# A change to a kernel

A Trainium2 kernel in raw Bass. Each change is traced through the code before it is run; then its result is given, and at the end why.

## The inputs

From the reference program:

~~~python
D_MODEL = 1024
BATCH = 1
SEQ = 512
DEPTH = 2
N_EVEN = (DEPTH + 1) // 2
N_ODD = DEPTH // 2
POOL_WINDOWS = (2, 4, 8, 16)
POOL_GROUPS = 4
POOL_WIDTH = D_MODEL // 2
POOL_GDIM = POOL_WIDTH // POOL_GROUPS
SGU_GROUPS = 4
SGU_WIDTH = D_MODEL // 2
SGU_GDIM = SGU_WIDTH // SGU_GROUPS
SGU_CHUNK = 128
EVEN_IN = POOL_WIDTH + 2 * SGU_WIDTH
EVEN_MIX = POOL_WIDTH + SGU_WIDTH
NSA_HEADS = 8
NSA_KV_GROUPS = 2
NSA_HPG = NSA_HEADS // NSA_KV_GROUPS
NSA_HEAD_DIM = 64
NSA_WIDTH = NSA_HEADS * NSA_HEAD_DIM
NSA_KV_WIDTH = NSA_KV_GROUPS * NSA_HEAD_DIM
CMP_BLOCK = 32
CMP_STRIDE = 16
CMP_HIDDEN = 128
SEL_BLOCK = 64
SEL_TOPK = 16
WINDOW = 512
Q_BLOCK = 128
FORCE_SCORE = 1.0e4
ROPE_THETA = 500000.0
ROPE_DIM = NSA_HEAD_DIM // 4
RET_HEADS = 4
RET_HEAD_DIM = 128
RET_WIDTH = RET_HEADS * RET_HEAD_DIM
RET_CHUNK = 128
RET_THETA = 10000.0
ODD_IN = NSA_WIDTH + 6 * NSA_KV_WIDTH + 3 * NSA_HEADS + 4 * RET_WIDTH
ODD_MIX = NSA_WIDTH + RET_WIDTH
NEG_INF = -1.0e30
SEG = 128
def setup_inputs(seed=0):
    out = dict(first_inputs(seed))
    for name, value in second_inputs(seed + 1).items():
        if name != "x":
            out[name + "_2"] = value
    return out
def setup_inputs(seed=0):
    import zlib
    import numpy as np
    out = dict(_drawn_inputs(seed))
    spreads = {}
    factors = {'ev_sgu_ln_b': 4.5,
     'od_cmp_k_pos': 8.0,
     'attn_norm_2': 3.878,
     'out_norm_dil_2': 5.611,
     'out_norm_fox_2': 5.974,
     'ffn_norm_2': 7.216,
     'b_router_group_2': 8.0,
     'b_router_expert_2': 8.0,
     'final_norm_2': 2.728}
    for name, (base, spread) in spreads.items():
        noise = np.random.default_rng([zlib.crc32(name.encode()), seed]).standard_normal(out[name].shape)
        drawn = base * np.exp(spread * noise) if base else spread * noise
        out[name] = __import__('jax').numpy.asarray(drawn.astype(out[name].dtype))
    for name, factor in factors.items():
        out[name] = (out[name] * factor).astype(out[name].dtype)
    return out
~~~

## The kernel

This version passes the check below. Parts that the changes do not touch are left out, as marked.

~~~python
import numpy as np
from contextlib import ExitStack
import concourse.bass as bass
from concourse import mybir
fp32 = mybir.dt.float32
fp32r = mybir.dt.float32r
bf16 = mybir.dt.bfloat16
i32 = mybir.dt.int32
ALU = mybir.AluOpType
ACT = mybir.ActivationFunctionType
AX = mybir.AxisListType
P = 128
D = 1024
T = 512
MT = T // P
KT = D // P
# ... lines 17 to 21 left out
DH = 64
NH = 8
# ... lines 24 to 35 left out
QC, KC_, VC_, KS_, VS_, KW_, VW_, GT_ = 0, 512, 640, 768, 896, 1024, 1152, 1280
RQ_, RK_, RV_, RG_ = 1304, 1816, 2328, 2840
QA_, KA_, VA_, QF_, KF_, VF_, FP_ = 0, 512, 1024, 1536, 2048, 2560, 3072
TW = 640
class Chain:
    def __init__(self, eng, sem, base=0):
        self.eng, self.sem, self.n = eng, sem, base
# ... lines 43 to 47 left out
def program(nc, a, out):
    h2_dram = nc.dram_tensor("h2_rows", [T, D], fp32).ap()
    slot_dram = nc.dram_tensor("expert_rows", [NB * HB, D], fp32).ap()
    bias_dram = nc.dram_tensor("distance_bias", [NH, TW], fp32).ap()
    ctx = ExitStack()
    with ctx:
        def sb(name, shape, dt=fp32):
            return ctx.enter_context(nc.sbuf_tensor(name, shape, dt))
        def sem(name):
            return ctx.enter_context(nc.semaphore(name))
# ... lines 58 to 61 left out
        OPS_R = nc.alloc_sbuf_tensor_at("OPS_R", [P, 2 * KT, T], fp32r, offset=OPS_AT)
# ... lines 63 to 65 left out
        HTH, HTL = OPS_R[:, 0:KT], OPS_R[:, KT:2 * KT]
        BIAS = OPS[:, KT:KT + NH]
        X = sb("X", [P, MT, D])
        Y = sb("Y", [P, MT, D])
        Z = sb("Z", [P, MT * OD])
        ST_AT = -(-nc.sbuf_base // 32) * 32
        sb("st_area", [P, 2112])
        ST = nc.alloc_sbuf_tensor_at("ST", [P, 2112], fp32, offset=ST_AT)
        ST_R = nc.alloc_sbuf_tensor_at("ST_R", [P, 2112], fp32r, offset=ST_AT)
        WK = sb("WK", [P, 3072])
# ... lines 76 to 78 left out
        SIL = WK[:, 0:1536].rearrange("p (s n) -> p s n", s=3)
        RAW = WK[:, 2048:3072].rearrange("p (s n) -> p s n", s=2)
        GP = sb("GP", [P, 2, D])
        STG = sb("STG", [P, 1056])
        ident = sb("ident", [P, P])
        ones = sb("ones", [P, P])
# ... lines 85 to 89 left out
        gains = sb("gains", [P, 7, KT])
        stat = sb("stat", [P, 64])
        PB = ctx.enter_context(nc.psum_tensor("PB", [P, 8, 512], fp32))
# ... lines 93 to 99 left out
        chunks = []
# ... lines 101 to 112 left out
        def split_chunk(eng, name, n, it=0):
# ... lines 114 to 121 left out
        def split_to(eng, name, n):
            for c in range(split_done[name], min(n, len(chunks))):
                if chunks[c]["words"]:
                    split_chunk(eng, name, c)
            split_done[name] = max(n, split_done[name])
        def wait_split(eng, n, it=0):
            eng.wait_ge(s_wlo, it * 3 + chunks[n]["splits"])
        def parts(n):
            o, w = (n % 3) * WR, chunks[n]["words"]
            return RING_R[:, o + HW:o + HW + w], RING_R[:, o:o + w]
        def product(o, x, w, start, stop):
            nc.tensor.matmul(o, x[0], w[0], start=start, stop=False)
            nc.tensor.matmul(o, x[0], w[1], start=False, stop=False)
            return nc.tensor.matmul(o, x[1], w[0], start=False, stop=stop)
# ... lines 136 to 142 left out
        class Sig:
            def __init__(self, name, total):
                if name not in shared:
                    shared[name] = [sem(name), 0]
                self.sem, self.base = shared[name]
                shared[name][1] += total
            def at(self, v):
                return self.sem, v + self.base
# ... lines 151 to 164 left out
            def squares(self, act, m):
                if self.src_by_tile:
                    act.wait_ge(self.ready[0][m], 16)
                else:
                    act.wait_ge(self.ready[0], self.ready[1](m))
                for i, (c0, c1) in enumerate(self.parts):
                    nc.scalar.activation(SIL[:, 0:2, :].rearrange("p a b -> p (a b)")[:, 0:c1 - c0],
                                         self.src[:, m, c0:c1], ACT.Square,
                                         accum_out=stat[:, 8 * i + m:8 * i + m + 1]).then_inc(self.sq.sem, 1)
                    act.wait_ge(*self.sq.at(m * len(self.parts) + i + 1))
                    nc.scalar.activation(stat[:, 16 + 8 * i + m:17 + 8 * i + m], stat[:, 8 * i + m:8 * i + m + 1],
                                         ACT.Sqrt, bias=stat[:, 60:61], scale=1.0 / (c1 - c0)).then_inc(self.stats.sem, 1)
# ... lines 177 to 189 left out
            def rows_scaled(self, dve, m):
                dve.wait_ge(*self.rec.at(m + 1))
                turned = lambda x: x.rearrange("q (p k) -> q p k", k=KT)
                nc.vector.scalar_tensor_tensor(Y[:, m, :].rearrange("q (k p) -> q p k", k=KT), turned(self.src[:, m, :]),
                                               stat[:, 32 + m:33 + m], turned(self.rows), ALU.mult, ALU.mult
                                               ).then_inc(self.xn.sem, 1)
            def reciprocals(self, dve, m):
                np_ = len(self.parts)
                for i in range(np_):
                    dve.wait_ge(*self.stats.at(m * np_ + i + 1))
                    nc.vector.reciprocal(stat[:, 32 + 8 * i + m:33 + 8 * i + m],
                                         stat[:, 16 + 8 * i + m:17 + 8 * i + m]).then_inc(self.rec.sem, 1)
# ... lines 202 to 339 left out
        class Down:
# ... lines 341 to 363 left out
                def chunk_ready(j):
                    wait_split(pe, self.n0 + j)
                    if self.ffn:
                        pe.wait_ge(*self.xlo.at(j + 1))
                    else:
                        for k in (2 * j, 2 * j + 1):
                            self.ready_k(pe, self.order[k])
                def tile(j, kk, m):
                    wh, wl = [x.rearrange("p (k n) -> p k n", n=D) for x in parts(self.n0 + j)]
                    n, k = 2 * j + kk, self.order[2 * j + kk]
                    for hf in range(2):
                        c, w = slice(m * P, (m + 1) * P), slice(hf * 512, (hf + 1) * 512)
                        t = product(PB[:, 2 * m + hf, :], (HTH[:, k % KT, c], HTL[:, k % KT, c]),
                                    (wh[:, kk, w], wl[:, kk, w]), start=(n == 0), stop=(n == self.nk - 1))
                    return t
# ... lines 379 to 430 left out
            def squares(self, act, m):
                act.wait_ge(*self.mm.at(m + 1))
                nc.scalar.activation(SIL[:, 0:2, :], PB[:, 2 * m:2 * m + 2, :], ACT.Square,
                                     accum_out=stat[:, m:m + 1]).then_inc(self.sq.sem, 1)
                act.wait_ge(*self.sq.at(m + 1))
                nc.scalar.activation(stat[:, 48 + m:49 + m], stat[:, m:m + 1], ACT.Sqrt,
                                     bias=stat[:, 60:61], scale=1.0 / D).then_inc(self.st.sem, 1)
            def added(self, dve, m):
# ... lines 439 to 488 left out
            def rows_act(self, act, norm):
                self.splits(act, "act")
                for m in range(MT):
                    norm.squares(act, m)
            def rows_dve(self, dve, norm):
# ... lines 494 to 515 left out
            def ready(self):
                return self.xr.sem, lambda m: self.xr.base + m + 1
# ... lines 518 to 558 left out
                def tile(it, k):
                    n, last = self.n0 + k, isinstance(it, int) and it * 3 + k == FT - 1
                    wait_split(pe, n, it)
                    pe.wait_ge(*self.hid.at(it * 3 + (k + 1)))
                    w = [x.rearrange("p (t k n) -> p t k n", t=2, k=KT) for x in parts(n)]
                    for t in range(2):
                        for kk in range(KT):
                            x = products(k, t, kk, w, slice(0, T))
                            if last and (t, kk) == (1, 1):
                                x.then_inc(self.rows01.sem, 1)
                        x.then_inc((self.gm if t == 0 else self.um).sem, 1)
# ... lines 570 to 573 left out
                def tile(it, k):
                    act.wait_ge(*self.gm.at(it * 3 + (k + 1)))
                    act.wait_ge(*self.hid.at(it * 3 + (k + 1)))
                    nc.scalar.activation(SIL[:, k, :], PB[:, BANK[k], :], ACT.Silu).then_inc(self.sl.sem, 1)
                    split_chunk(act, "act", self.n0 + k + 2, it)
# ... lines 579 to 584 left out
                def tile(it, k):
                    split_chunk(dve, "dve", self.n0 + k + 2, it)
                    if isinstance(it, int) and it * 3 + k == FT - 1:
                        down.split_hidden(dve, "dve", 0)
                    dve.wait_ge(*self.sl.at(it * 3 + (k + 1)))
                    dve.wait_ge(*self.um.at(it * 3 + (k + 1)))
                    nc.vector.tensor_tensor(Zt[:, bass.ds(it * 3 + k, 1), :].rearrange("p a t -> p (a t)"),
                                            PB[:, BANK[k] + 1, :], SIL[:, k, :], ALU.mult).then_inc(self.hid.sem, 1)
# ... lines 593 to 597 left out
        def wait_gain(eng, r):
            eng.wait_ge(s_gain[r % 2], 16 * (r // 2 + 1))
        def load_gain(eng, r):
            src = gain_rows[r].rearrange("(a n) -> a n", a=1).to_broadcast([P, D])
# ... lines 602 to 685 left out
        def even_act(act):
            act.wait_ge(e_bn, 2 * MT)
            nc.scalar.activation(stat[:, 40:44], bnag[:, :, 1], ACT.Sqrt, bias=stat[:, 61:62], scale=1.0).then_inc(e_sd.sem, 1)
            for g in range(4):
# ... lines 690 to 693 left out
                if g >= 1:
                    act.wait_ge(*e_pm.at(g))
                    nc.scalar.activation(mixed[:, g - 1, :], PB[:, 3 + (g - 1) % 2, :], ACT.Copy,
                                         scale=pscale[:, g - 1:g]).then_inc(e_ya.sem, 1)
# ... lines 698 to 809 left out
        def angles_dve(dve, ch):
            dve.wait_ge(s_od, 16 * 11)
            ang, kk, t1 = [SIL[:, i, 0:MT * 72] for i in range(3)]
# ... lines 813 to 1011 left out
        def cmp_turn(pe, i):
# ... lines 1013 to 1018 left out
            for g in range(2):
                for m in range(MT):
                    rows = Zo[:, m, base + g * DH:base + (g + 1) * DH]
# ... lines 1022 to 1025 left out
        def cmp_blocks(i):
            dve = nc.vector
            dve.wait_ge(s_od, 16 * 11)
            for g in range(2):
                dve.wait_ge(c_t, 2 * i + g + 1)
                src = PB[:, g, 1:T]
# ... lines 1032 to 1071 left out
            def at(*calls):
                def go(pe):
                    for f, x in calls:
                        f(pe, x)
                return go
# ... lines 1077 to 1151 left out
        NSA = [(c, i, r) for c in range(4) for i in range(MT) for r in range(2)]
        NU = len(NSA)
# ... lines 1154 to 1158 left out
        Pc = WK[:, 1024:2048].rearrange("p (a n) -> p a n", a=2)
        PTc = WK[:, 2048:3072].rearrange("p (a n) -> p a n", a=2)
# ... lines 1161 to 1167 left out
        a_s = Sig("attn_scores", NU)
        a_mx = Sig("attn_max", NU)
        a_ex = Sig("attn_exp", 2 * NU)
        a_t = Sig("attn_PT_mm", 2 * NU)
        a_pa = Sig("attn_PT_head0", NU)
# ... lines 1173 to 1180 stand in the diff
            def scores(u):
                c, i, r = NSA[u]
                w = width(u)
                if u >= 2:
                    pe.wait_ge(*a_ex.at(2 * u - 2))
                for a in range(2):
                    h = slice(a * DH, (a + 1) * DH)
# ... lines 1188 to 1192 left out
            def turned(u):
                for a in range(2):
                    pe.wait_ge(*normed_at(u, a))
                    for b in range(width(u) // P):
                        t = nc.tensor.transpose(PB[:, 4 + a, b * P:(b + 1) * P], PRn[u % 2][:, a, b * P:(b + 1) * P], ident[:])
                    t.then_inc(a_t.sem, 1)
# ... lines 1199 to 1205 left out
            def values(u):
# ... lines 1207 to 1213 left out
                nb = width(u) // P
                for b in range(nb):
                    for a in range(2):
                        v0 = (VS_, VW_)[r] + a * DH
# ... lines 1218 to 1270 left out
        def nsa_act(act):
            def exps(u):
# ... lines 1273 to 1275 left out
                for a in range(2):
                    nc.scalar.activation(PRn[u % 2][:, a, 0:width(u)], PB[:, 2 * (u % 2) + a, 0:width(u)], ACT.Exp,
                                         bias=nmax[:, u % 2, a:a + 1],
                                         accum_out=nden[:, u // 2 % 4, u % 2, a:a + 1]).then_inc(a_ex.sem, 1)
            exps(0)
            for u in range(NU):
                if u + 1 < NU:
                    exps(u + 1)
                if u == 1:
                    act.wait_ge(a_cr, 2)
                    nc.scalar.activation(WK[:, 1024:2048], WK[:, 1024:2048], ACT.Exp).then_inc(a_ce, 1)
                if u in CMP_AT:
                    act.wait_ge(a_cs, CMP_AT[u] + 2)
                    nc.scalar.activation(PTc[:, CMP_AT[u], :], PB[:, 7, :], ACT.Copy).then_inc(a_cp, 1)
# ... lines 1290 to 1295 left out
                if u in SPLIT_AT:
                    split_to(act, "act", d_od.n0 + SPLIT_AT[u])
                act.wait_ge(*a_t.at(2 * u + 1))
                w = width(u)
                nc.scalar.activation(PTn[u % 2][:, 0, 0:w], PB[:, 4, 0:w], ACT.Copy).then_inc(a_pa.sem, 1)
            act.wait_ge(*a_o.at(4))
            y_high(act, 3, 7)
        def nsa_dve(dve):
            def maxima(u):
                dve.wait_ge(*a_s.at(u + 1))
                b = 2 * (u % 2)
                nc.vector.tensor_reduce(nmax[:, u % 2, :], PB[:, b:b + 2, 0:width(u)], AX.X, ALU.max, negate=True).then_inc(a_mx.sem, 1)
            def normed(u):
                dve.wait_ge(*a_ex.at(2 * u + 2))
# ... lines 1310 to 1316 stand in the diff
            cs = PB[:, 4:6, :].rearrange("p a (j n) -> p a j n", n=NQ)
            nc.vector.tensor_reduce(cmax[:], cs, AX.X, ALU.max, negate=True).then_inc(a_cr, 1)
            dve.wait_ge(a_cr, 1)
            dve.wait_ge(*t_gn.at(RH))
            nc.vector.tensor_tensor(Pc.rearrange("p a (j n) -> p a j n", n=NQ), cs,
                                    cmax[:].unsqueeze(3).to_broadcast([P, 2, 16, NQ]), ALU.add).then_inc(a_cr, 1)
            for u in range(NU):
                normed(u)
                if u + 2 < NU:
                    maxima(u + 2)
                if u == 2:
                    dve.wait_ge(a_ce, 1)
                    nc.vector.tensor_reduce(cden[:], Pc.rearrange("p a (j n) -> p a j n", n=NQ), AX.X, ALU.add).then_inc(a_cr, 1)
                    dve.wait_ge(a_cr, 3)
                    nc.vector.reciprocal(cden[:], cden[:]).then_inc(a_cr, 1)
# ... lines 1332 to 1338 left out
                if u - 1 in SPLIT_AT:
                    split_to(dve, "dve", d_od.n0 + SPLIT_AT[u - 1])
                dve.wait_ge(*a_t.at(2 * u + 2))
                w = width(u)
                nc.vector.tensor_copy(PTn[u % 2][:, 1, 0:w], PB[:, 5, 0:w]).then_inc(a_pb.sem, 1)
            y_low(dve, 3, 7)
# ... lines 1345 to 1352 stand in the diff
            g = 12 * a + 3 * c + 1 + r
            return eng.tensor_scalar(p, p, nosc[:, u % 4, a:a + 1], gate_s[:, i, g:g + 1], ALU.mult, ALU.mult)
        def nsa_pool(pool):
# ... lines 1356 to 1363 stand in the diff
                    p = Pc[:, a, :].rearrange("p (j n) -> p j n", n=NQ)
                    nc.gpsimd.tensor_tensor(p, p, cden[:, a, :].unsqueeze(2).to_broadcast([P, 16, NQ]), ALU.mult).then_inc(a_cr, 1)
# ... lines 1366 to 1369 left out
        d_od = Down("od_out", KT, a["od_w_out"][0], 2, y_ready, order=Y_SEQ, ready_m=lambda eng, m: eng.wait_ge(*y_lo.at(KT)))
        n4 = Norm("n4", X, d_od.ready(), [(0, D)], gain=3)
        f1 = GateUp("ffn1", n4, a["ffn_w_gate"][1], a["ffn_w_up"][1])
        d_f1 = Down("ffn1_down", FT, a["ffn_w_down"][1], 3, ffn=f1)
        n5 = Norm("n5", X, d_f1.ready(), [(0, D)], gain=4)
        Z2 = Z[:, 0:MT * W2].rearrange("p (m n) -> p m n", m=MT)
        Z2 = Z[:, 0:MT * W2].rearrange("p (m n) -> p m n", m=MT)
        turned_in = lambda base: [Z2[:, m, base:base + 512] for m in range(MT)]
        qk_T = [WK[:, 0:2048].rearrange("p (c t) -> p c t", c=4), turned_in(KA_), turned_in(QA_), turned_in(KF_)]
        kdT, qdT, kfT, qfT = [[t[:, c, :] for c in range(4)] if i == 0 else t for i, t in enumerate(qk_T)]
        T_SETS = [(KA_, kdT, 1.0), (QA_, qdT, 0.125), (KF_, kfT, 1.0), (QF_, qfT, 0.125)]
        PR2 = ST[:, 0:2048].rearrange("p (s a n) -> p s a n", s=2, a=2)
        PT2 = turned_in(QF_)
        PT2 = [[PT2[2 * s + a].rearrange("p (k n) -> p k n", k=4) for a in range(2)] for s in range(2)]
        JUNK = WK[:, 2048:3072]
        rb = sb("rb", [NH * 4, NH])
        bfr = sb("bfr", [NH, 1])
# ... lines 1387 to 1390 left out
        g_dr = sem("forget_dram")
        g_ck = sem("forget_table")
# ... lines 1393 to 1396 left out
        q_mm2 = sem("two_T_mm")
        q_te = {"act": sem("two_T_act"), "dve": sem("two_T_dve")}
# ... lines 1399 to 1405 stand in the diff
        p_2 = Proj("in2", n5, a["w_in_2"][0], FP_, Z2, alt, order=[1, 0, 2, 4, 3, 5], banks=4)
        def forget_split_act():
            nc.scalar.wait_ge(s_2, 16 * 3)
            nc.scalar.wait_ge(b_dr, 16)
            nc.scalar.activation(fp_h, fp_raw, ACT.Copy).then_inc(g_w, 1)
# ... lines 1411 to 1413 left out
        def forget_pe(pe):
            pe.wait_ge(g_w, 2)
            turned_wait(pe, 2)
            wh, wl = [x.rearrange("p (k n) -> p k n", k=KT) for x in (fp_h, fp_l)]
# ... lines 1418 to 1423 left out
        def turn_pe(s):
            def go(pe):
                base = T_SETS[s][0]
                p_2.wait_cols(pe, (1, 2, 4, 5)[s])
# ... lines 1428 to 1436 left out
        def turn_take(s):
            def go(eng):
                base, dst, scale = T_SETS[s]
# ... lines 1440 to 1479 left out
        def bias_dve(dve):
            dve.wait_ge(b_mm, 1)
            for k, (c0, c1) in enumerate(((0, 512), (512, TW))):
                nc.vector.tensor_tensor(brow[:, c0:c1], PB[0:NH, 4 + k, 0:c1 - c0], badd[:, c0:c1], ALU.add).then_inc(b_sb, 1)
        bias_raw = [GP[:].rearrange("p s n -> p (s n)").rearrange("p (h t) -> p h t", h=4), Y[:, :, 512:1024]]
        def load_bias(pool, half):
            src = bass.AP(bias_dram.tensor, half * 4 * TW, [[1, P], [TW, 4], [1, T]])
            pool.dma_start(bias_raw[half], src).then_inc(b_ld, 16)
        TWO = [(f, c, i) for f in range(2) for c in range(4) for i in range(MT)]
        NU2 = len(TWO)
        Y2_AT = {24: 0, 26: 1, 27: 2, 29: 3}
        tmin = sb("two_min", [P, 2, 2])
        tden = sb("two_den", [P, 4, 2])
        t_qk = Sig("attn_scores", NU2)
        t_mx = Sig("attn_max", 2 * NU2)
        t_ex = Sig("attn_exp", 2 * NU2)
# ... lines 1496 to 1522 stand in the diff
                                         start=True, stop=(f == 0))
                if f == 1:
                    for a in range(2):
# ... lines 1526 to 1597 stand in the diff
                                         bias=tmin[:, u % 2, a:a + 1], scale=-1.0,
                                         accum_out=tden[:, u % 4, a:a + 1]).then_inc(t_ex.sem, 1)
            exps(0)
# ... lines 1601 to 1682 stand in the diff
        brt = Zr(36)
        strict = Zr(P)
# ... lines 1685 to 1885 left out
        def load_down(eng, s):
            for b in range(2):
                rows = slice((2 * pair_of[s] + b) * P, (2 * pair_of[s] + b + 1) * P)
                eng.dma_start(moe_d[s % 2][:, b].rearrange("p j n -> p (j n)"), w_rows[2][rows, :]
                              ).then_inc(m_wd[s % 2], 16)
        def moe_sync(sp):
            def load_gate_up(p):
                for b in range(2):
                    rows = slice((2 * p + b) * P, (2 * p + b + 1) * P)
# ... lines 1895 to 2071 left out
        def last_dve(dve):
# ... lines 2073 to 2080 left out
            def normed(m):
                dve.wait_ge(*l_st.at(m + 1))
                nc.vector.reciprocal(stat[:, 32 + m:33 + m], stat[:, 16 + m:17 + m]).then_inc(l_r.sem, 1)
                dve.wait_ge(*l_r.at(m + 1))
                nc.vector.scalar_tensor_tensor(Y[:, m, :], X[:, m, :], stat[:, 32 + m:33 + m], GP[:, 1, :],
                                               ALU.mult, ALU.mult).then_inc(l_y.sem, 1)
# ... lines 2087 to 2091 left out
        def last_act(act):
            nc.scalar.activation(stat[:, 62:63], stat[:, 60:61], ACT.Sqrt)
            for m in range(MT):
                act.wait_ge(*l_a.at(2 * (m + 1)))
                nc.scalar.activation(SIL[:, 0:2, :].rearrange("p a b -> p (a b)"), X[:, m, :], ACT.Square,
                                     accum_out=stat[:, m:m + 1]).then_inc(l_sq.sem, 1)
                act.wait_ge(*l_sq.at(m + 1))
                nc.scalar.activation(stat[:, 16 + m:17 + m], stat[:, m:m + 1], ACT.Sqrt, bias=stat[:, 60:61],
                                     scale=1.0 / D).then_inc(l_st.sem, 1)
# ... lines 2101 to 2104 left out
        def _(sp):
            sp.wait_ge(s_init, 1)
            sp.dma_start(ident[:], a["c_ident"]).then_inc(s_const, 16)
            x_v = a["x"][0].rearrange("(m p) n -> p m n", p=P)
            sp.dma_start(X[:, 0, :], x_v[:, 0, :]).then_inc(s_x[0], 16)
            load_chunk(sp, 0)
            sp.dma_start(X[:, 1, :], x_v[:, 1, :]).then_inc(s_x[1], 16)
            sp.dma_start(X[:, 2, :], x_v[:, 2, :]).then_inc(s_x[2], 16)
            sp.dma_start(X[:, 3, :], x_v[:, 3, :]).then_inc(s_x[3], 16)
            load_chunk(sp, 1)
            load_chunk(sp, 2)
# ... lines 2116 to 2121 stand in the diff
                sp.wait_ge(*l_y.at(m + 1))
                sp.dma_start(out_v[:, m, :], Y[:, m, :]).then_inc(s_out, 16)
            sp.wait_ge(s_out, 16 * MT)
        @block.gpsimd
        def _(pool):
            nc.gpsimd.memset(ones[:], 1.0).then_inc(s_init, 1)
            nc.gpsimd.memset(hidc[:], 0.0).then_inc(c_z, 1)
            nc.gpsimd.memset(zero_b[:], 0.0).then_inc(c_z, 1)
            nc.gpsimd.memset(stat[:, 60:61], 1e-6).then_inc(s_init, 1)
            nc.gpsimd.memset(stat[:, 61:62], 1e-5).then_inc(s_init, 1)
            for i, v in enumerate((a["ln_mix_pre"][0], a["ln_mix_pre"][1], a["ln_ffn_pre"][0], a["ln_ffn_pre"][1],
                                   a["attn_norm_2"][0])):
                pool.dma_start(gains[:, i, :], v.rearrange("(k p) -> p k", p=P), allow_slow_non_contiguous=True
# ... lines 2135 to 2159 left out
            for dst, src in ((bfr[:], a["b_forget_2"].rearrange("a h -> h a")), (rb[:], a["rel_bias_2"]),
                             (ST[:, 2048:2048 + KT * NH].rearrange("p (k n) -> p k n", k=KT),
                              a["w_in_2"][0].rearrange("(k p) n -> p k n", p=P)[:, :, FP_:FP_ + NH])):
                pool.dma_start(dst, src, allow_slow_non_contiguous=True).then_inc(s_2, 16)
            for dst, src in ((ohot, a["c_onehot"]), (badd, a["c_badd"].to_broadcast([NH, TW]))):
                pool.dma_start(dst, src, allow_slow_non_contiguous=True).then_inc(s_2b, 16)
# ... lines 2166 to 2170 left out
            pool.wait_ge(*d_f0.xr.at(MT))
# ... lines 2172 to 2182 left out
            pool.wait_ge(*d_f1.xr.at(MT))
            load_bias(pool, 0)
            pool.wait_ge(*n5.ready_tile(MT - 1))
            load_bias(pool, 1)
# ... lines 2187 to 2200 stand in the diff
                             (brt[:, 4:36], a["b_router_expert_2"].to_broadcast([P, NE])),
                             (strict, a["c_strict"]),
                             (Z[:, o_io:o_io + n_io], a["c_iotas"])):
                pool.dma_start(dst, src, allow_slow_non_contiguous=True).then_inc(s_rc, 16)
            moe_clear(pool)
            for m in range(MT):
                pool.wait_ge(*n6.xn.at(m + 1))
                pool.dma_start(h2_dram[m * P:(m + 1) * P, :], Y[:, m, :]).then_inc(s_h2, 16)
# ... lines 2209 to 2211 left out
        def _(act):
            act.wait_ge(s_init, 3)
            nc.scalar.activation(stat[:, 62:63], stat[:, 60:61], ACT.Sqrt).then_inc(s_init, 1)
# ... lines 2215 to 2223 left out
            n1.squares(act, 3)
            n1.scale(act, 3)
# ... lines 2226 to 2234 left out
            d_od.act(act, n4)
            f1.act(act)
# ... lines 2237 to 2243 stand in the diff
        @block.vector
        def _(dve):
            dve.wait_ge(s_const, 16)
            n1.reciprocals(dve, 0)
            dve.wait_ge(s_gain_n1, 16)
            n1.reciprocals(dve, 1)
            n1.evac(dve, 0)
            split_to(dve, "dve", 1)
            n1.low(dve, 0)
            n1.evac(dve, 1)
            n1.reciprocals(dve, 2)
            n1.low(dve, 1)
            n1.reciprocals(dve, 3)
            n1.evac(dve, 2)
            n1.low(dve, 2)
            n1.evac(dve, 3)
# ... lines 2260 to 2268 left out
            d_od.dve(dve, n4)
            f1.dve(dve, d_f1)
# ... lines 2271 to 2277 stand in the diff
        @block.tensor
        def _(pe):
            pe.wait_ge(s_init, 3)
            pe.wait_ge(s_const, 16)
            n1.turn(pe, 0)
            n1.turn(pe, 1)
            p_ev.pe(pe, {(0, 0, 1): lambda pe: n1.turn(pe, 2), (0, 0, 2): lambda pe: n1.turn(pe, 3)})
# ... lines 2285 to 2291 left out
            d_od.pe(pe, n4)
            f1.pe(pe, d_od)
# ... lines 2294 to 2300 stand in the diff
    f = np.float32
    p, c = np.arange(P)[:, None], np.arange(P)[None, :]
# ... lines 2303 to 2349 left out
~~~

## The check

Each version is built for the chip and then run in the instruction-level simulator with its race detector on. The run must end, and the outputs must be finite and agree with the reference within bounds. A version can fail by a data race, a semaphore race, a deadlock, NaN or inf, wrong values, a read of memory that it has not written, or a refusal by the build. The simulator fills memory that was never written with NaN and refuses most reads of bytes that still belong to an earlier tile.

## Change 1, to the kernel above

~~~diff
--- before.py
+++ after.py
@@ -1173,8 +1173,8 @@
         a_pb = Sig("attn_PT_head1", NU)
         a_o = Sig("attn_out_mm", 4)
         a_r = Sig("attn_scale", NU)
-        a_n0 = sem("attn_rows_head0")
-        a_n1 = sem("attn_rows_head1")
+        a_n0 = Sig("attn_rows_head0", NU // 2)
+        a_n1 = Sig("attn_rows_head1", NU + NU // 2)
         def width(u):
             return (NSA[u][1] + 1) * P
         def nsa_pe(pe):
@@ -1310,7 +1310,7 @@
                 nc.vector.reciprocal(nosc[:, u % 4, 0:2], nden[:, u // 2 % 4, u % 2, :]).then_inc(a_r.sem, 1)
                 dve.wait_ge(*a_r.at(u + 1))
                 if width(u) > 2 * P:
-                    rows_scaled(nc.vector, u, 0).then_inc(a_n0, 1)
+                    rows_scaled(nc.vector, u, 0).then_inc(a_n0.sem, 1)
             maxima(0)
             maxima(1)
             dve.wait_ge(a_cs, 1)
@@ -1345,8 +1345,8 @@
         def normed_at(u, a):
             wide = sum(width(v) > 2 * P for v in range(u + 1))
             if a == 0 and width(u) > 2 * P:
-                return a_n0, wide
-            return a_n1, 2 * (u + 1) - wide - (1 if a == 0 else 0)
+                return a_n0.at(wide)
+            return a_n1.at(2 * (u + 1) - wide - (1 if a == 0 else 0))
         def rows_scaled(eng, u, a):
             c, i, r = NSA[u]
             p = PRn[u % 2][:, a, 0:width(u)]
@@ -1356,8 +1356,8 @@
             for u in range(NU):
                 pool.wait_ge(*a_r.at(u + 1))
                 if width(u) <= 2 * P:
-                    rows_scaled(nc.gpsimd, u, 0).then_inc(a_n1, 1)
-                rows_scaled(nc.gpsimd, u, 1).then_inc(a_n1, 1)
+                    rows_scaled(nc.gpsimd, u, 0).then_inc(a_n1.sem, 1)
+                rows_scaled(nc.gpsimd, u, 1).then_inc(a_n1.sem, 1)
                 if u in (2, 4):
                     a = u // 2 - 1
                     pool.wait_ge(a_cr, 5)
@@ -1399,7 +1399,7 @@
         lfT, ltT = STG[0:NH, 0:512], STG[0:NH, 512:1024]
         leT, lzT = JUNK[0:NH, 0:512], JUNK[0:NH, 512:1024]
         c_dram = nc.dram_tensor("forget_sums", [NH, T], fp32).ap()
-        CK = HTL.bitcast(fp32)
+        CK = [Y[:, h % 4, h // 4 * 512:h // 4 * 512 + 512] for h in range(NH)]
         g_w = sem("forget_weights_split")
         fp_raw = ST[:, 2048:2048 + KT * NH]
         fp_h, fp_l = ST_R[:, 0:KT * NH], ST_R[:, 2048:2048 + KT * NH]
@@ -1496,27 +1496,51 @@
         t_tr = Sig("attn_PT_mm", 2 * NU2)
         t_pa = Sig("attn_PT_head0", NU2)
         t_pb = Sig("attn_PT_head1", NU2)
-        t_pv = Sig("attn_out_mm", NU2)
+        t_out = Sig("attn_out_mm", 8)
         t_iv = Sig("attn_scale", NU2)
-        t_oe = Sig("attn_out", NU2)
+        t_n0 = Sig("attn_rows_head0", NU2 // 2)
+        t_n1 = Sig("attn_rows_head1", NU2 + NU2 // 2)
         t_sq = Sig("norm_square", 2 * MT)
         t_st = Sig("norm_stats", 2)
         t_rs = Sig("norm_rstd", 2)
-        t_yn = {"dil": sem("two_dil_normed"), "act": sem("two_fox_normed_act"), "dve": sem("two_fox_normed_dve")}
-        t_ym = Sig("attn_yT_mm", KT)
+        t_acc = sem("two_squares_added")
+        t_ss = sem("two_squares_mm")
+        t_sc = sem("two_squares_taken")
+        t_half = sem("two_dil_out_mm")
+        t_hx = sem("two_dil_out_added")
         t_yh = Sig("attn_y_high", KT)
         t_yl = Sig("attn_y_low", KT)
+        ACC = [JUNK[:, 0:512], WK[:, 0:512]]
+        SQ = JUNK[:, 512:1024]
+        SUMS_AT = 22
         def width2(u):
             return (TWO[u][2] + 1) * P
-        def turn_y2(k, bank):
+        def normed2_at(u, a):
+            wide = sum(width2(v) > 2 * P for v in range(u + 1))
+            if a == 0 and width2(u) > 2 * P:
+                return t_n0.at(wide)
+            return t_n1.at(2 * (u + 1) - wide - (1 if a == 0 else 0))
+        def rows2_scaled(eng, u, a):
+            p = PR2[:, u % 2, a, 0:width2(u)]
+            return eng.tensor_scalar(p, p, tden[:, u % 4, a:a + 1], None, ALU.mult)
+        def sums_pe(pe, f, o):
+            pe.wait_ge(t_acc, 3 * (f + 1))
             for m in range(MT):
-                t = nc.tensor.transpose(PB[:, bank, m * P:(m + 1) * P], Y[:, m, k * P:(k + 1) * P], ident[:])
-            t.then_inc(t_ym.sem, 1)
+                t = nc.tensor.matmul(o[:, m:m + 1], ACC[f][:, m * P:(m + 1) * P], ones[:, 0:1], start=True, stop=True)
+            t.then_inc(t_ss, 1)
+        def sums_dve(dve, f, o):
+            dve.wait_ge(t_ss, f + 1)
+            nc.vector.tensor_copy(stat[:, 8 + 4 * f:12 + 4 * f], o).then_inc(t_sc, 1)
+        DIL_SUMS, FOX_SUMS = PB[:, 0, 508:512], PB[:, 6, 0:4]
         def two_pe(pe):
             def scores(u):
                 f, c, i = TWO[u]
                 w = width2(u)
                 q, k = ((qdT, kdT), (qfT, kfT))[f]
+                if u >= 2:
+                    pe.wait_ge(*t_ex.at(2 * u - 2))
+                if u == SUMS_AT + 2:
+                    sums_pe(pe, 0, DIL_SUMS)
                 for a in range(2):
                     h = slice(a * DH, (a + 1) * DH)
                     t = nc.tensor.matmul(PB[:, 2 * (u % 2) + a, 0:w], q[c][h, i * P:(i + 1) * P], k[c][h, 0:w],
@@ -1526,72 +1550,64 @@
                         t = nc.tensor.matmul(PB[:, 2 * (u % 2) + a, i * P:w], ident_b[:], causal_b[:], start=False, stop=True)
                 t.then_inc(t_qk.sem, 1)
             def turned(u):
-                pe.wait_ge(*t_ex.at(2 * u + 2))
-                if u:
-                    pe.wait_ge(*t_pa.at(u))
-                    pe.wait_ge(*t_pb.at(u))
                 for a in range(2):
+                    pe.wait_ge(*normed2_at(u, a))
                     for b in range(width2(u) // P):
                         t = nc.tensor.transpose(PB[:, 4 + a, b * P:(b + 1) * P], PR2[:, u % 2, a, b * P:(b + 1) * P], ident[:])
                     t.then_inc(t_tr.sem, 1)
             def values(u):
                 f, c, i = TWO[u]
-                if u:
-                    pe.wait_ge(*t_oe.at(u))
+                n = 4 * f + c
+                if i == 0 and n >= 2:
+                    pe.wait_ge(*t_yl.at(n - 1))
+                    pe.wait_ge(*t_sq.at(n - 1))
                 pe.wait_ge(*t_pa.at(u + 1))
                 pe.wait_ge(*t_pb.at(u + 1))
                 v0 = (VA_, VF_)[f] + c * P
                 nb = width2(u) // P
-                for a in range(2):
-                    for b in range(nb):
-                        t = nc.tensor.matmul(PB[:, 6, a * DH:(a + 1) * DH], PT2[u % 2][a][:, b, :],
-                                             Z2[:, b, v0 + a * DH:v0 + (a + 1) * DH], start=(b == 0), stop=(b == nb - 1))
-                t.then_inc(t_pv.sem, 1)
+                for b in range(nb):
+                    for a in range(2):
+                        t = nc.tensor.matmul(PB[a * DH:(a + 1) * DH, 6 + n % 2, i * P:(i + 1) * P],
+                                             Z2[:, b, v0 + a * DH:v0 + (a + 1) * DH], PT2[u % 2][a][:, b, :],
+                                             start=(b == 0), stop=(b == nb - 1))
+                if i == MT - 1:
+                    t.then_inc(t_out.sem, 1)
             p_2.wait_all(pe)
             turned_wait(pe, 4)
             scores(0)
             scores(1)
             for u in range(NU2):
-                turned(u)
                 if u + 2 < NU2:
                     scores(u + 2)
                 if u >= 1:
                     values(u - 1)
-                if u in Y2_AT:
-                    k = Y2_AT[u]
-                    pe.wait_ge(t_yn["dil"], MT)
-                    if k:
-                        pe.wait_ge(*t_yl.at(k))
-                    turn_y2(k, 7)
+                turned(u)
             values(NU2 - 1)
-        def two_last_pe(pe):
-            pe.wait_ge(t_yn["act"], 2)
-            pe.wait_ge(t_yn["dve"], 2)
-            for k in range(4, KT):
-                turn_y2(k, k)
-        def y2_high(act, k, bank):
-            act.wait_ge(*t_ym.at(k + 1))
-            nc.scalar.activation(HTH[:, k, :], PB[:, bank, :], ACT.Copy, scale=gains[:, 5, k:k + 1]).then_inc(t_yh.sem, 1)
-        def y2_low(dve, k, bank):
+        def y2_high(act, k):
+            act.wait_ge(*t_out.at(k + 1))
+            nc.scalar.activation(HTH[:, k, :], PB[:, 6 + k % 2, :], ACT.Copy, scale=gains[:, 5, k:k + 1]).then_inc(t_yh.sem, 1)
+        def y2_low(dve, k):
             dve.wait_ge(*t_yh.at(k + 1))
-            nc.vector.scalar_tensor_tensor(HTL[:, k, :], PB[:, bank, :], gains[:, 5, k:k + 1], HTH[:, k, :].bitcast(fp32),
+            dve.wait_ge(*t_sq.at(k + 1))
+            nc.vector.scalar_tensor_tensor(HTL[:, k, :], PB[:, 6 + k % 2, :], gains[:, 5, k:k + 1], HTH[:, k, :].bitcast(fp32),
                                            ALU.mult, ALU.subtract).then_inc(t_yl.sem, 1)
-        def square2(act, half, m):
-            n = MT * half + m
-            if n >= 2:
-                act.wait_ge(*t_sq.at(n - 1))
-            nc.scalar.activation(JUNK[:, n % 2 * 512:n % 2 * 512 + 512], Y[:, m, half * 512:(half + 1) * 512], ACT.Square,
-                                 accum_out=stat[:, 4 * half + m:4 * half + m + 1]).then_inc(t_sq.sem, 1)
+        def square2(act, k):
+            f, c = k // 4, k % 4
+            if k:
+                act.wait_ge(t_acc, 3 * f + max(c - 1, 0))
+            nc.scalar.activation(SQ if c else ACC[f], PB[:, 6 + k % 2, :], ACT.Square).then_inc(t_sq.sem, 1)
         def root2(act, half):
-            act.wait_ge(*t_sq.at(MT * (half + 1)))
-            nc.scalar.activation(stat[:, 16 + 4 * half:20 + 4 * half], stat[:, 4 * half:4 * half + 4], ACT.Sqrt,
+            act.wait_ge(t_sc, half + 1)
+            nc.scalar.activation(stat[:, 24 + 4 * half:28 + 4 * half], stat[:, 8 + 4 * half:12 + 4 * half], ACT.Sqrt,
                                  bias=stat[:, 60:61], scale=1.0 / 512).then_inc(t_st.sem, 1)
         def rstd2(dve, half):
             dve.wait_ge(*t_st.at(half + 1))
-            nc.vector.reciprocal(stat[:, 32 + 4 * half:36 + 4 * half], stat[:, 16 + 4 * half:20 + 4 * half]).then_inc(t_rs.sem, 1)
+            nc.vector.reciprocal(stat[:, 40 + 4 * half:44 + 4 * half], stat[:, 24 + 4 * half:28 + 4 * half]).then_inc(t_rs.sem, 1)
         def two_act(act):
             def exps(u):
                 act.wait_ge(*t_mx.at(2 * u + 2))
+                if u >= 2:
+                    act.wait_ge(*t_tr.at(2 * u - 2))
                 w = width2(u)
                 for a in range(2):
                     nc.scalar.activation(PR2[:, u % 2, a, 0:w], PB[:, 2 * (u % 2) + a, 0:w], ACT.Exp,
@@ -1601,82 +1617,160 @@
             for u in range(NU2):
                 if u + 1 < NU2:
                     exps(u + 1)
+                if u >= 5 and u % 4 == 1:
+                    y2_high(act, u // 4 - 1)
+                    square2(act, u // 4 - 1)
+                if u == SUMS_AT + 1:
+                    split_to(act, "act", d_2.n0 + 3)
                 act.wait_ge(*t_tr.at(2 * u + 1))
                 w = width2(u)
                 nc.scalar.activation(PT2[u % 2][0][:, 0:w // P, :].rearrange("p k n -> p (k n)"), PB[:, 4, 0:w], ACT.Copy
                                      ).then_inc(t_pa.sem, 1)
-                if 17 <= u < 21:
-                    act.wait_ge(*t_oe.at(NU2 // 2))
-                    square2(act, 0, u - 17)
-                if u == 21:
-                    root2(act, 0)
-                if u - 1 in Y2_AT:
-                    y2_high(act, Y2_AT[u - 1], 7)
-            for m in range(MT):
-                act.wait_ge(*t_oe.at(NU2 - MT + m + 1))
-                square2(act, 1, m)
+            y2_high(act, KT - 1)
+            square2(act, KT - 1)
+            root2(act, 0)
             root2(act, 1)
-            act.wait_ge(*t_rs.at(2))
-            for m in range(2):
-                nc.scalar.activation(Y[:, m, 512:1024], Y[:, m, 512:1024], ACT.Copy, scale=stat[:, 36 + m:37 + m]
-                                     ).then_inc(t_yn["act"], 1)
-            for k in range(4, KT):
-                y2_high(act, k, k)
         def two_dve(dve):
             def maxima(u):
                 f, c, i = TWO[u]
                 w = width2(u)
                 dve.wait_ge(*t_qk.at(u + 1))
+                if u == SUMS_AT + 2:
+                    sums_dve(dve, 0, DIL_SUMS)
                 for a in range(2):
                     h = 2 * c + a
-                    table = CK[:, h, 0:w] if f else bias_raw[h // 4][:, h % 4, w - 1::-1]
+                    table = CK[h][:, 0:w] if f else bias_raw[h // 4][:, h % 4, w - 1::-1]
                     s = PB[:, 2 * (u % 2) + a, 0:w]
                     nc.vector.tensor_tensor_reduce(s, s, table, -1.0, 3.0e38, ALU.add, ALU.min, tmin[:, u % 2, a:a + 1]
                                                    ).then_inc(t_mx.sem, 1)
-            def inverse(u):
+            def normed(u):
+                dve.wait_ge(*t_ex.at(2 * u + 2))
                 nc.vector.reciprocal(tden[:, u % 4, :], tden[:, u % 4, :]).then_inc(t_iv.sem, 1)
-            def scaled(u):
-                f, c, i = TWO[u]
-                dve.wait_ge(*t_iv.at(u + 1))
-                dve.wait_ge(*t_pv.at(u + 1))
-                y = Y[:, i, f * 512 + c * P:f * 512 + (c + 1) * P]
-                nc.vector.tensor_tensor(y.rearrange("p (a d) -> p a d", a=2), PB[:, 6, 0:P].rearrange("p (a d) -> p a d", a=2),
-                                        tden[:, u % 4, :].unsqueeze(2).to_broadcast([P, 2, DH]), ALU.mult).then_inc(t_oe.sem, 1)
+                if width2(u) > 2 * P:
+                    dve.wait_ge(*t_iv.at(u + 1))
+                    rows2_scaled(nc.vector, u, 0).then_inc(t_n0.sem, 1)
             dve.wait_ge(b_ld, 32)
             maxima(0)
             maxima(1)
             for u in range(NU2):
+                normed(u)
+                if u + 2 in (16, 24):
+                    dve.wait_ge(g_ck, 16 * (u // 8))
+                if u + 2 < NU2:
+                    maxima(u + 2)
+                if u >= 6 and u % 4 == 2:
+                    y2_low(dve, u // 4 - 1)
+                if u == SUMS_AT + 2:
+                    split_to(dve, "dve", d_2.n0 + 3)
                 dve.wait_ge(*t_tr.at(2 * u + 2))
                 w = width2(u)
                 nc.vector.tensor_copy(PT2[u % 2][1][:, 0:w // P, :].rearrange("p k n -> p (k n)"), PB[:, 5, 0:w]).then_inc(t_pb.sem, 1)
-                if u + 2 == NU2 // 2:
-                    dve.wait_ge(g_ck, 16)
-                if u + 2 < NU2:
-                    maxima(u + 2)
-                dve.wait_ge(*t_ex.at(2 * u + 2))
-                inverse(u)
-                if u:
-                    scaled(u - 1)
-                if u == 22:
-                    rstd2(dve, 0)
-                if u - 1 in Y2_AT:
-                    y2_low(dve, Y2_AT[u - 1], 7)
-            scaled(NU2 - 1)
+            y2_low(dve, KT - 1)
+            rstd2(dve, 0)
+            sums_dve(dve, 1, FOX_SUMS)
             rstd2(dve, 1)
-            dve.wait_ge(*t_rs.at(2))
-            for m in range(2, MT):
-                nc.vector.tensor_scalar(Y[:, m, 512:1024], Y[:, m, 512:1024], stat[:, 36 + m:37 + m], None, ALU.mult
-                                        ).then_inc(t_yn["dve"], 1)
-            for k in range(4, KT):
-                y2_low(dve, k, k)
         def two_pool(pool):
-            pool.wait_ge(*t_rs.at(1))
+            def added(k):
+                f, c = k // 4, k % 4
+                if c:
+                    pool.wait_ge(*t_sq.at(k + 1))
+                    if c >= 2:
+                        pool.wait_ge(t_acc, 3 * f + c - 1)
+                    nc.gpsimd.tensor_tensor(ACC[f], ACC[f], SQ, ALU.add).then_inc(t_acc, 1)
+            for u in range(NU2):
+                pool.wait_ge(*t_iv.at(u + 1))
+                if width2(u) <= 2 * P:
+                    rows2_scaled(nc.gpsimd, u, 0).then_inc(t_n1.sem, 1)
+                rows2_scaled(nc.gpsimd, u, 1).then_inc(t_n1.sem, 1)
+                if u >= 6 and u % 4 == 2:
+                    added(u // 4 - 1)
+            added(KT - 1)
+        def load_sums(sp, half):
+            if half == 0:
+                sp.wait_ge(g_dr, 16)
+            else:
+                sp.wait_ge(g_ck, 16)
+                sp.wait_ge(*t_mx.at(NU2))
+            src = bass.AP(c_dram.tensor, half * 4 * T, [[0, P], [T, 4], [1, T]])
+            sp.dma_start(Y[:, :, half * 512:(half + 1) * 512], src).then_inc(g_ck, 16)
+        d_2 = Down("out2", KT, a["w_out_2"][0], None, lambda eng, k: eng.wait_ge(*t_yl.at(k + 1)))
+        chunks[d_2.n0 + 1]["done"] = t_half, MT
+        n6 = Norm("n6", X, d_2.ready(), [(0, D)], rows=GP[:, 0, :], split=False)
+        def out2_pe(pe):
+            def tile(j, m, start, stop):
+                wh, wl = [x.rearrange("p (k n) -> p k n", n=D) for x in parts(d_2.n0 + j)]
+                for kk in range(2):
+                    k, c = 2 * j + kk, slice(m * P, (m + 1) * P)
+                    for hf in range(2):
+                        w = slice(hf * 512, (hf + 1) * 512)
+                        t = product(PB[:, 2 * m + hf, :], (HTH[:, k, c], HTL[:, k, c]), (wh[:, kk, w], wl[:, kk, w]),
+                                    start=(start and kk == 0), stop=(stop and kk == 1))
+                return t
+            def chunk_ready(j):
+                wait_split(pe, d_2.n0 + j)
+                pe.wait_ge(*t_yl.at(2 * j + 2))
+            for j in range(2):
+                chunk_ready(j)
+                for m in range(MT):
+                    if (j, m) == (0, 2):
+                        pe.wait_ge(*t_yl.at(KT))
+                        sums_pe(pe, 1, FOX_SUMS)
+                    if (j, m) == (0, 3):
+                        pe.wait_ge(t_sc, 2)
+                    t = tile(j, m, j == 0, j == 1)
+                    if j == 1:
+                        t.then_inc(t_half, 1)
+                if j == 0:
+                    t.then_inc(d_2.free.sem, 1)
             for m in range(MT):
-                nc.gpsimd.tensor_scalar(Y[:, m, 0:512], Y[:, m, 0:512], stat[:, 32 + m:33 + m], None, ALU.mult
-                                        ).then_inc(t_yn["dil"], 1)
-        d_2 = Down("out2", KT, a["w_out_2"][0], None, lambda eng, k: eng.wait_ge(*t_yl.at(k + 1)),
-                   ready_m=lambda eng, m: eng.wait_ge(*t_yl.at(2 * m + 2)))
-        n6 = Norm("n6", X, d_2.ready(), [(0, D)], rows=GP[:, 0, :], split=False)
+                pe.wait_ge(t_hx, m + 1)
+                for j in (2, 3):
+                    if m == 0:
+                        chunk_ready(j)
+                    if m == MT - 1:
+                        n6.turn(pe, j - 2)
+                    t = tile(j, m, j == 2, j == 3)
+                t.then_inc(d_2.mm.sem, 1)
+        def out2_act(act):
+            split_to(act, "act", d_2.n0 + 4)
+            for m in range(MT):
+                n6.squares(act, m)
+        def out2_dve(dve):
+            def half(f, m):
+                src = PB[:, 2 * m:2 * m + 2, :].rearrange("p a b -> p (a b)")
+                return nc.vector.scalar_tensor_tensor(X[:, m, :], src, stat[:, 40 + 4 * f + m:41 + 4 * f + m], X[:, m, :],
+                                                      ALU.mult, ALU.add)
+            def dil_added(m):
+                dve.wait_ge(t_half, m + 1)
+                dve.wait_ge(*t_rs.at(1))
+                half(0, m).then_inc(t_hx, 1)
+            def added(m):
+                dve.wait_ge(*d_2.mm.at(m + 1))
+                dve.wait_ge(*t_rs.at(2))
+                dve.wait_ge(t_hx, m + 1)
+                half(1, m).then_inc(d_2.xr.sem, 1)
+            dil_added(0)
+            dil_added(1)
+            dil_added(2)
+            split_to(dve, "dve", d_2.n0 + 4)
+            dil_added(3)
+            wait_gain(dve, 4)
+            added(0)
+            n6.reciprocals(dve, 0)
+            n6.rows_scaled(dve, 0)
+            added(1)
+            n6.reciprocals(dve, 1)
+            n6.rows_scaled(dve, 1)
+            added(2)
+            n6.evac(dve, 0)
+            n6.reciprocals(dve, 2)
+            n6.rows_scaled(dve, 2)
+            n6.evac(dve, 1)
+            added(3)
+            n6.evac(dve, 2)
+            n6.reciprocals(dve, 3)
+            n6.rows_scaled(dve, 3)
+            n6.evac(dve, 3)
         o_ = [0]
         Zr = lambda words: (Z[:, o_[0]:o_[0] + words], o_.__setitem__(0, o_[0] + words))[0]
         wrt = Zr(KT * 36).rearrange("p (k n) -> p k n", k=KT)
@@ -2116,6 +2210,9 @@
             for n in range(3, len(chunks)):
                 if n == d_od.n0 + 3:
                     moe_fill(sp)
+                if n == d_2.n0 + 3:
+                    load_sums(sp, 0)
+                    load_sums(sp, 1)
                 load_chunk(sp, n)
             moe_sync(sp)
             for m in range(MT):
@@ -2187,14 +2284,10 @@
             nc.gpsimd.memset(lzT, 0.0).then_inc(g_z, 1)
             pool.wait_ge(g_ch, 5)
             pool.dma_start(c_dram[:, :], ltT).then_inc(g_dr, 16)
-            pool.wait_ge(g_dr, 16)
-            pool.wait_ge(*p_2.mm.at((MT + 1) * len(p_2.cols)))
-            pool.dma_start(CK.rearrange("p h t -> p (h t)"), bass.AP(c_dram.tensor, 0, [[0, P], [1, NH * T]])).then_inc(g_ck, 16)
-            pool.wait_ge(*t_mx.at(NU2))
+            two_pool(pool)
             load_gain(pool, 4)
             load_gain(pool, 5)
-            two_pool(pool)
-            pool.wait_ge(*t_pv.at(NU2))
+            pool.wait_ge(*t_out.at(KT))
             for dst, src in ((wrt[:, :, 0:4], a["w_router_group_2"][0].rearrange("(p k) n -> p k n", p=P)),
                              (wrt[:, :, 4:36], a["w_router_expert_2"][0].rearrange("(p k) n -> p k n", p=P)),
                              (brt[:, 0:4], a["b_router_group_2"].to_broadcast([P, 4])),
@@ -2237,7 +2330,7 @@
             d_f1.act(act, n5)
             p_2.take(act, "act", {0: forget_split_act, 3: forget_act}, {1: turn_take(0), 2: turn_take(1), 4: turn_take(2), 5: turn_take(3)})
             two_act(act)
-            d_2.rows_act(act, n6)
+            out2_act(act)
             router_act(act)
             moe_act(act)
             last_act(act)
@@ -2271,7 +2364,7 @@
             d_f1.dve(dve, n5)
             p_2.take(dve, "dve", {0: forget_split_dve, 3: forget_dve}, {1: turn_take(0), 2: turn_take(1), 4: turn_take(2), 5: turn_take(3)})
             two_dve(dve)
-            d_2.rows_dve(dve, n6)
+            out2_dve(dve)
             router_dve(dve)
             moe_dve(dve)
             last_dve(dve)
@@ -2294,7 +2387,7 @@
             d_f1.pe(pe, n5)
             p_2.pe(pe, {**d_f1.turns(n5), (1, 1): turn_pe(0), (2, 1): turn_pe(1), (3, 1): forget_pe, (4, 1): turn_pe(2), (5, 1): turn_pe(3)})
             two_pe(pe)
-            d_2.pe(pe, n6, two_last_pe)
+            out2_pe(pe)
             router_pe(pe)
             moe_pe(pe)
 def shape_constants():
~~~

### Trace

1. Hunks in order.
- `a_n0`, `a_n1` become `Sig`s with totals 16 and 48; their increments and `normed_at` follow.
- `CK` moves from `HTL` into eight [P,512] slices of `Y`.
- The two-attention block now normalises probability rows (`t_n0`, `t_n1`), keeps output transposed in banks 6/7, and squares into `ACC`/`SQ`, both in `WK`. Column sums go to banks 0 and 6, and stat columns 8–15, 24–31, 40–47 are used.
- `load_sums` puts two DMAs on the SP queue.
- `out2_pe/act/dve` replace the generic `Down` calls, with new `t_half`, `t_hx` and a changed chunk `done`.
- Pool runs `two_pool` before `load_gain`, then waits `t_out.at(KT)`.

2. Do the shared totals match? NU and NU2 are 32. Rows i=2,3 are wide, so head 0 on DVE gives 16, and Pool gives 16·2+16=48. For u=0, `normed2_at` yields n1 values 1 and 2. For u=2, a=0 gives n0=1, and a=1 gives 6−1=5: four from u=0,1 plus one. At u=31 the values are n0=16, n1=48. `t_out` receives eight increments, `t_sq` eight, `t_st` two, `t_rs` two. All bases stay right for later users of the names.

3. Scores and exponentials. `scores(u)` waits `t_ex.at(2 * u - 2)`, that is, both heads of u−2, the last users of that bank pair. `exps(u)` overwrites `PR2[u%2]` after `t_tr.at(2 * u - 2)`, both transposes of u−2. For u=2 that value is 2, for u=31 it is 60. The `tmin` slot is rewritten by `maxima(u+2)` only after `normed(u)` waited `t_ex.at(2*u+2)`.

4. Who scales `PR2` before the transpose reads it? DVE waits `t_iv` before its wide head 0; Pool waits `t_iv` for the rest; `turned(u)` waits per head. Banks 4 and 5 are rewritten in `turned(u)` after `values(u-1)` waited `t_pa.at(u)` and `t_pb.at(u)`. ACT refills `PT2[u%2]` after `t_tr.at(2u+1)`, and that transpose is issued behind `values(u-1)`, so `values(u-2)` is complete: PE matmuls complete in program order by the Trainium skill's TensorE page.

5. `values` shape: stationary [128,64], moving [128,128], output 64 partitions at 0 or 64. The two heads interleave accumulation groups in one bank. Does one head's start clear the other's bits? The skill's PSUM page makes the zero region bank × written quadrants; heads own quadrants 0–1 and 2–3. Starting i=1 clears bits of finished i=0 columns, not data. No sum is damaged.

6. Reuse of banks 6/7. n=2 starts at u=8, executed in PE iteration 9, waiting `t_yl.at(1)` and `t_sq.at(1)`. ACT supplies high and square at u=5 (needs `values(3)`, PE iteration 4), DVE the low at u=6. For n=7: PE iteration 29 needs `t_yl` 6, DVE u=26, ACT u=25, `t_out` 6 at PE iteration 24. DVE waits `t_sq.at(k + 1)` before reading, so ACT and DVE never read the bank together.

7. `SQ` and `ACC` hand-over. Square k=1 waits 0; k=2 waits `t_acc` 1; k=3 waits 2; k=4 and 5 wait 3; k=6 waits 4; k=7 waits 5. Each value is the add that consumed the previous `SQ`. Pool adds k=1 at u=10 (square at ACT u=9), k=2 at 14, k=6 at 30, k=7 after the loop. The waits run strictly backward in u, so no cycle forms. `ACC[1]` is `kdT[0]`, last read by scores u=3, and is written at ACT u=21. `ACC[0]` covers forget scratch, whose chain Pool awaited at `g_ch` 5 before any `two_pool` row.

8. DIL sums at `scores(24)`. Bank 0 was freed by `t_ex.at(46)`; `sums_pe` waits `t_acc` 3, produced at Pool u=18. Does `scores(24)` overwrite columns 508–511? Its width is 128, so it does not, and a start clears bits only. DVE waits `t_qk.at(25)` and `t_ss` 1 before the copy. `scores(26)` returns to bank 0 only after `exps(24)`, itself behind DVE's maxima. The [128,1] product with `ones` sums channel partitions, giving token m·128+p at column m, as `half` expects.

9. `load_sums`. Half 0 waits `g_dr` 16 and fills `Y[:, :, 0:512]`, heads 0–3. Its earlier readers are the n5 transposes, queued on PE ahead of `forget_pe`, which the forget chain follows. Half 1 waits `g_ck` 16, so the two DMAs do not share the count in flight, and `t_mx.at(NU2)`: 32 increments, precisely f=0, so `bias_raw[1]` is dead. DVE waits 16 at u+2=16 and 32 at u+2=24. Head 4 starts at u=24. SP reaches this before `load_chunk(n0+3)`; chunks n0..n0+2 are already requested, so the splits at u=23/24 are fed.

10. Tail. `out2_pe` tiles m=0,1 use banks 0–3, all exponentials being complete. Banks 4,5 at m=2 follow `values(31)`, which waited both copies. At m=2 `t_yl.at(KT)` frees banks 6,7; `sums_pe` writes bank 6; m=3 waits `t_sc` 2. Possible cycle: DVE `rstd2(0)` needs ACT `root2(0)`, which needs only `t_sc` 1; `sums_dve` 1 needs PE, which needs Pool `t_acc` 6, which needs `t_sq` 8, already given. `root2(1)` then has `t_sc` 2. It is acyclic.

11. Projection. Chunks 0,1 carry k=0..3 with start at the first; DVE adds with stat 40+m after `t_half` and `t_rs` 1. PE restarts the banks after `t_hx`. Chunk 3's load needs chunk 0 freed, incremented after j=0; its split on DVE stands after `dil_added(2)`, needing only `t_half` 3, which j=1 gives without waits. `added(m)` waits `t_hx`, covering `X`. n6 uses stat m, 16+m, 32+m; nothing overlaps 40–47.

12. n6 turns 0 and 1 stand inside m=3; DVE gives `xn` 2 before `added(2)`, and that waits `mm` 3, so m=3 proceeds. Turns 2,3 and the `done` entries of chunks 0, 2 and 3 sit in left-out lines and cannot be checked.

13. `load_gain` overwrites `GP` (f=0 bias) after Pool saw `t_iv.at(32)`, behind all maxima on DVE. The `wrt` DMA overwrites `Z` after `t_out.at(KT)`, the last value product. `HTH` writes begin at ACT u=5, after `p_2.wait_all(pe)`. `Y2_AT` is merely unused.

14. Weighing: no printed line leaves an access unordered or a wait unmet. The riskiest new access is the half-1 DMA over live `bias_raw[1]`, closed by `sp.wait_ge(*t_mx.at(NU2))`; next is bank 0 shared with sums, closed by the `t_ex.at(46)` and `t_ss` waits. The remaining risk is the unseen turn and chunk bookkeeping. The forecast is a pass.

Verdict before the run: it passes the check (chance of passing: 80 in 100).

### Result

The version passed the check. It also gave the right result on a Trainium2 chip.

## Why change 1 passed

A near version failed with a semaphore race:

~~~text
SemaphoreRace: DVE (I-3847) waits for semaphore $197 forget_table >= 16, which can be met by SP (I-413) (incremented it to 16) and also by SP (I-415) (incremented it to 32): on hardware the wait may pass after either.
~~~

From that version to this one:

~~~diff
--- before.py
+++ after.py
@@ -1690,8 +1690,10 @@
                 sp.wait_ge(g_dr, 16)
             else:
+                sp.wait_ge(g_ck, 16)
                 sp.wait_ge(*t_mx.at(NU2))
             src = bass.AP(c_dram.tensor, half * 4 * T, [[0, P], [T, 4], [1, T]])
             sp.dma_start(Y[:, :, half * 512:(half + 1) * 512], src).then_inc(g_ck, 16)
         d_2 = Down("out2", KT, a["w_out_2"][0], None, lambda eng, k: eng.wait_ge(*t_yl.at(k + 1)))
+        chunks[d_2.n0 + 1]["done"] = t_half, MT
         n6 = Norm("n6", X, d_2.ready(), [(0, D)], rows=GP[:, 0, :], split=False)
         def out2_pe(pe):
~~~

The easiest place to break is the forget table. `load_sums` fills `Y` with two DMAs that both increment `g_ck`, while DVE waits for 16 before `maxima(16)` and for 32 before `maxima(24)`. The half 1 DMA is held by `sp.wait_ge(g_ck, 16)`, so only half 0 can meet the first wait, and 32 means both have landed.

The near version lacked that wait. Half 1 then waited only for `t_mx.at(NU2)`, the 32 increments of f=0. `maxima(15)` supplies the last of them in DVE's u=13 trip, before the `g_ck` wait in the u=14 trip. Both DMAs could be in flight, which is the message: `forget_table >= 16` can be met by SP (I-413) or SP (I-415). The Trainium skill's DMA page gives the same rule: engines finish independently, so two DMAs sharing a semaphore in flight can fill the count before the first has landed. DVE could then read heads 0 to 3 early; on a chip, not run.

`t_mx.at(NU2)` does a different job: it protects `bias_raw[1]`, which lies under half 1. The near version also lacked `chunks[d_2.n0 + 1]["done"] = t_half, MT`; the message does not mention it, and its effect alone is not run.

The trace in hindsight. The forecast was right. Step 9 decided it: it quotes the `g_ck` 16 wait and concludes that the two DMAs do not share the count in flight, which is what the near version's message confirms. Step 14 ranks `t_mx.at(NU2)` as the closing line of that DMA; this closes only the overwrite of `bias_raw[1]`.

Step 11 is false twice. "needing only `t_half` 3": `dil_added` also waits `t_rs.at(1)`, given earlier by `rstd2(0)`. "which j=1 gives without waits": `chunk_ready(1)` waits for the split and `t_yl.at(4)`, both already met.

Step 12 leaves turns 2 and 3 and the other `done` entries to left-out lines, and step 9's account of earlier `Y` readers rests partly on such lines; the pass settles these doubts for this version.

To carry over. When a change splits one load into two DMAs on one semaphore and the consumer waits for 16 and then 32, check that the second DMA's issue is ordered after the first one's full 16, for example by a wait of the issuing engine or of the consumer; a wait that protects the destination's old readers does not by itself order the two.
